# A change to a kernel

A Trainium2 kernel in raw Bass. Each change is traced through the code before it is run; then its result is given, and at the end why.

## The inputs

From the reference program:

~~~python
D_MODEL = 1024
BATCH = 1
SEQ = 512
DEPTH = 1
CHUNK = 64
Q_BLOCK = 128
N_HEADS = 8
QK_NOPE_DIM = 64
QK_ROPE_DIM = 32
V_HEAD_DIM = 64
Q_LORA_RANK = 512
KV_LORA_RANK = 256
MLA_WIDTH = N_HEADS * V_HEAD_DIM
ROPE_THETA = 10000.0
POOL_WINDOWS = (2, 4, 8, 16)
N_POOL_GROUPS = len(POOL_WINDOWS)
POOL_WIDTH = D_MODEL // 2
POOL_GROUP_DIM = POOL_WIDTH // N_POOL_GROUPS
MIX_WIDTH = MLA_WIDTH + POOL_WIDTH
IN_COLS = Q_LORA_RANK + KV_LORA_RANK + QK_ROPE_DIM + POOL_WIDTH
D_FF = 2816
LN_EPS = 1e-5
RMS_EPS = 1e-6
N_SUBLAYERS = 3
ALPHA = (2.0 * DEPTH) ** 0.25
BETA = (8.0 * DEPTH) ** -0.25
kernel_name = "hybrid_mla_multiscale_pool_macaron_deepnorm_adaln"
_drawn_inputs = setup_inputs
def setup_inputs(seed: int = 0) -> dict:
    key = jax.random.key(seed)
    ks = jax.random.split(key, 24)
    f32 = jnp.float32
    def nrm(k, shape, scale):
        return jax.random.normal(k, shape, f32) * scale
    x = jax.random.normal(ks[0], (BATCH, SEQ, D_MODEL), f32)
    c = jax.random.normal(ks[1], (BATCH, D_MODEL), f32)
    offsets = jax.random.randint(ks[2], (BATCH, 1), 0, 1024, dtype=jnp.int32)
    positions = offsets + jnp.arange(SEQ, dtype=jnp.int32)[None, :]
    return {
        'x': x,
        'c': c,
        'positions': positions,
        'ln_in_g': 1.0 + nrm(ks[3], (D_MODEL,), 0.02),
        'ln_in_b': nrm(ks[4], (D_MODEL,), 0.02),
        'w_ada': nrm(ks[5], (DEPTH, D_MODEL, N_SUBLAYERS * 3 * D_MODEL), 0.5 * D_MODEL ** -0.5),
        'b_ada': nrm(ks[6], (DEPTH, N_SUBLAYERS * 3 * D_MODEL), 0.02),
        'ffn1_w_in': nrm(ks[7], (DEPTH, D_MODEL, 2 * D_FF), D_MODEL ** -0.5),
        'ffn1_w_out': nrm(ks[8], (DEPTH, D_FF, D_MODEL), BETA * D_FF ** -0.5),
        'w_in': nrm(ks[9], (DEPTH, D_MODEL, IN_COLS), D_MODEL ** -0.5),
        'q_norm_g': 1.0 + nrm(ks[10], (DEPTH, Q_LORA_RANK), 0.02),
        'kv_norm_g': 1.0 + nrm(ks[11], (DEPTH, KV_LORA_RANK), 0.02),
        'w_uq': nrm(ks[12], (DEPTH, Q_LORA_RANK, N_HEADS * (QK_NOPE_DIM + QK_ROPE_DIM)), Q_LORA_RANK ** -0.5),
        'w_ukv': nrm(ks[13], (DEPTH, KV_LORA_RANK, N_HEADS * (QK_NOPE_DIM + V_HEAD_DIM)), KV_LORA_RANK ** -0.5),
        'pool_w': nrm(ks[14], (DEPTH, N_POOL_GROUPS, POOL_GROUP_DIM, POOL_GROUP_DIM), POOL_GROUP_DIM ** -0.5),
        'pool_b': nrm(ks[15], (DEPTH, N_POOL_GROUPS, POOL_GROUP_DIM), 0.02),
        'pool_scale': 1.0 + nrm(ks[16], (DEPTH, POOL_WIDTH), 0.02),
        'w_out': nrm(ks[17], (DEPTH, MIX_WIDTH, D_MODEL), BETA * MIX_WIDTH ** -0.5),
        'ffn2_w_in': nrm(ks[18], (DEPTH, D_MODEL, 2 * D_FF), D_MODEL ** -0.5),
        'ffn2_w_out': nrm(ks[19], (DEPTH, D_FF, D_MODEL), BETA * D_FF ** -0.5),
        'post_ln_g': 1.0 + nrm(ks[20], (DEPTH, N_SUBLAYERS, D_MODEL), 0.02),
        'post_ln_b': nrm(ks[21], (DEPTH, N_SUBLAYERS, D_MODEL), 0.02),
    }
def setup_inputs(seed=0):
    import zlib
    import numpy as np
    out = dict(_drawn_inputs(seed))
    spreads = {}
    factors = {'ln_in_g': 3.003,
     'ln_in_b': 2.864,
     'b_ada': 5.94,
     'q_norm_g': 8.0,
     'kv_norm_g': 8.0,
     'w_uq': 5.049,
     'pool_b': 8.0,
     'pool_scale': 8.0}
    for name, (base, spread) in spreads.items():
        noise = np.random.default_rng([zlib.crc32(name.encode()), seed]).standard_normal(out[name].shape)
        drawn = base * np.exp(spread * noise) if base else spread * noise
        out[name] = __import__('jax').numpy.asarray(drawn.astype(out[name].dtype))
    for name, factor in factors.items():
        out[name] = (out[name] * factor).astype(out[name].dtype)
    return out
~~~

## The kernel

This version passes the check below. Parts that the changes do not touch are left out, as marked.

~~~python
import math
from contextlib import ExitStack
import numpy as np
import concourse.bass as bass
from concourse import mybir
P = 128
TOK = 512
D = 1024
KD = D // P
D_FF = 2816
FT = D_FF // P
HEADS, NOPE, ROPE, VDIM = 8, 64, 32, 64
QR, KVR = 512, 256
KQ, KKV = QR // P, KVR // P
WINDOWS = (2, 4, 8, 16)
NPG = len(WINDOWS)
PADW = 16
CHUNK = 64
# ... lines 19 to 24 stand in the diff
LEAD = 3
# ... lines 26 to 31 stand in the diff
DOWN = DPM * KD
N_PROJ = 2 + 1 + KQ + NPG
MIX = N_PROJ + 1 + 1 + HEADS // 2 + KD
F1 = 0
F1_DOWN = F1 + UP
MX = F1_DOWN + DOWN
U_KNOPE = MX + N_PROJ
U_V = U_KNOPE + 1
U_UQ = U_V + 1
# ... lines 41 to 45 left out
C_LNG = 0
C_LNB = C_LNG + 4 * KD
C_BADA = C_LNB + 4 * KD
C_QG = C_BADA + 9 * KD
# ... lines 50 to 53 left out
C_SIGN = C_FREQ + 1
C_RCNT = C_SIGN + 1
C_ID = C_RCNT + PADW
COLS = C_ID + P
ADA = 9 * KD
# ... lines 59 to 92 left out
def split_next(base, i):
    if base != F1:
        return base + i + LEAD
    if i < SLOTS:
        return EARLY + i
    return i + LEAD if i + LEAD >= EARLY + SLOTS else None
def up_bank(f, t):
    if f == 0:
        return 2 * t if t < EARLY // 2 else 2 * ((t - EARLY // 2) % 2)
# ... lines 102 to 107 left out
def build(nc, xT, wunits, ada_w, c_rows, pos_rows, cols_dram, pool_w, outT):
    F32, F32R, BF16, I32 = (mybir.dt.float32, mybir.dt.float32r, mybir.dt.bfloat16, mybir.dt.int32)
    ALU, ACT, AX = mybir.AluOpType, mybir.ActivationFunctionType, mybir.AxisListType
    ADD, SUB, MUL = ALU.add, ALU.subtract, ALU.mult
    with ExitStack() as ctx:
        def sb(name, shape, dt=F32, where=ctx):
            return where.enter_context(nc.sbuf_tensor(name, shape, dt))
        def sem(name):
            return ctx.enter_context(nc.semaphore(name))
        cols = sb("cols", [P, COLS])
        mod = sb("mod", [P, ADA])
        modb = sb("modb", [P, ADA])
# ... lines 120 to 123 left out
        h_hi = sb("h_hi", [P, KD, TOK], F32R)
        h_lo = sb("h_lo", [P, KD, TOK], F32R)
        x = sb("x", [P, KD, TOK])
# ... lines 127 to 129 left out
        act_t = sb("act_t", [P, 2, TOK])
        s_sum = sb("s_sum", [P, TOK])
        q_sum = sb("q_sum", [P, TOK])
        sq = sb("sq", [P, 2, TOK])
        var = sb("var", [P, TOK])
        y0 = sb("y0", [P, TOK])
        tmp = sb("tmp", [P, TOK])
        rstd = sb("rstd", [P, TOK])
        shift = sb("shift", [P, TOK])
        scale1 = sb("scale1", [P, 3, KD])
        G = sb("G", [P, 3, KD])
# ... lines 141 to 148 stand in the diff
        ident = cols[:, C_ID:C_ID + P]
        def parts(n, lo, hi):
            if SLOTS <= n < EARLY:
                return w_hi_early[:, n - SLOTS, lo:hi], w_lo_early[:, n - SLOTS, lo:hi]
            return w_hi[:, w_slot(n), lo:hi], w_lo[:, w_slot(n), lo:hi]
        with ExitStack() as start:
            ada_first = sb("ada_first", [P, FIRST_RING, D], F32, start)
# ... lines 156 to 162 stand in the diff
            trstd = sb("trstd", [P, QB], F32, start)
            tshift = sb("tshift", [P, QB], F32, start)
        ffn_ctx = ExitStack()
        a_hi1 = sb("a_hi1", [P, FT, TOK], F32R, ffn_ctx)
        a_lo1 = sb("a_lo1", [P, FT, TOK], F32R, ffn_ctx)
        c_act = sb("c_act", [P, D], F32, ffn_ctx)
# ... lines 169 to 171 left out
        cqn_hi = sb("cqn_hi", [P, KQ, TOK], F32R, mix_ctx)
        cqn_lo = sb("cqn_lo", [P, KQ, TOK], F32R, mix_ctx)
        ckvn_hi = sb("ckvn_hi", [P, KKV, TOK], F32R, mix_ctx)
        ckvn_lo = sb("ckvn_lo", [P, KKV, TOK], F32R, mix_ctx)
        ckv = sb("ckv", [P, KKV, TOK], F32, mix_ctx)
        cq = sb("cq", [P, KQ, TOK], F32, mix_ctx)
        u = sb("u", [P, NPG, PADW + TOK], F32, mix_ctx)
        wsum = sb("wsum", [P, 2, PADW + TOK], F32, mix_ctx)
        Q = sb("Q", [P, HEADS, TOK], F32, mix_ctx)
        K = sb("K", [P, HEADS, TOK], F32, mix_ctx)
        V = sb("V", [P, QB, HEADS * VDIM], F32, mix_ctx)
        pt_even = sb("pt_even", [P, QB, TOK], F32, mix_ctx)
        poolw = sb("poolw", [P, NPG * P], F32, mix_ctx)
        nmax = sb("nmax", [P, HEADS * QB], F32, mix_ctx)
        psums = sb("psums", [P, HEADS * QB], F32, mix_ctx)
        pinv = sb("pinv", [P, HEADS * QB], F32, mix_ctx)
        mix_ctx.close()
        ffn_ctx = ExitStack()
        a_hi2 = sb("a_hi2", [P, FT, TOK], F32R, ffn_ctx)
        a_lo2 = sb("a_lo2", [P, FT, TOK], F32R, ffn_ctx)
        ffn_ctx.close()
        prob = cq
        PT = [pt_even[:, :, :], u[:, :, PADW:PADW + TOK]]
        kr = V[:, 1, :]
        rope_t = tmp
        pos_i = V[:, 0, :].bitcast(I32)
        ang, turns, k1, k2, r1, r2, r3 = (Q[:, j, :] for j in range(7))
        bank = [ctx.enter_context(nc.psum_tensor(f"bank{b}", [P, TOK], F32)) for b in range(8)]
        Y0, MEAN, SQR = 4, 6, 7
        s_cols, s_pos = sem("cols_loaded"), sem("pos_loaded")
        s_c, s_poolw = sem("c_loaded"), sem("poolw_loaded")
        s_x = [sem(f"x_loaded{i}") for i in range(X_LOADS)]
        s_ada1 = [sem(f"ada_first_loaded{i}") for i in range(FIRST_RING)]
        s_raw = [sem(f"raw_loaded{i}") for i in range(SLOTS)]
        s_ada = [sem(f"ada_loaded{i}") for i in range(2)]
        s_adadone = sem("ada_tiles_done")
        s_cact = sem("c_act_ready")
        s_ones, s_pad = sem("ones_ready"), sem("pad_ready")
        s_hi, s_lo = sem("w_hi_done"), sem("w_lo_done")
        s_used = sem("units_used")
        s_col = sem("derived_columns")
        s_out = sem("out_stored")
        s_bn, s_tv = sem("x_stats"), sem("x_root")
# ... lines 215 to 221 stand in the diff
        s_cc = [sem(f"shift_copied{p}") for p in range(4)]
        s_xs = [sem(f"x_shifted{p}") for p in range(4)]
        s_acc = [sem(f"sums_done{p}") for p in range(4)]
        s_st = [sem(f"stats_done{p}") for p in range(4)]
        s_rq = [sem(f"root_act{p}") for p in range(4)]
        s_rv = [sem(f"root_dve{p}") for p in range(4)]
        s_nx = [sem(f"normal_steps{p}") for p in range(4)]
        s_hf = [sem(f"h_full{p}") for p in range(4)]
        s_hh = [sem(f"h_hi_done{p}") for p in range(4)]
        s_hl = [sem(f"h_lo_done{p}") for p in range(4)]
# ... lines 232 to 256 left out
        T_Q = T_V + QB
        T_PL = T_Q + HEADS
        T_END = T_PL + NPG
        BY = (["a"] * 2 + ["d"] + ["a"] * KQ + ["d"] * NPG + ["ad"] * (HEADS // 2) + ["a"] * QB
# ... lines 261 to 277 left out
        def res_done(p):
            return (s_res[p], KD) if p else (s_tfree, KD)
        def attn_steps():
            n = HEADS * QB
            for k in range(n + 6):
                yield (k, k if k < n else None, k - 1 if 0 <= k - 1 < n else None,
                       k - 3 if 0 <= k - 3 < n else None,
                       (k - 4) // QB if (k - 4) % QB == QB - 1 and 0 <= k - 4 < n else None,
                       (k - 5) // QB if (k - 5) % QB == QB - 1 and 0 <= k - 5 < n else None)
        @block.sync
        def _(sp):
            sp.dma_start(cols[:], cols_dram).then_inc(s_cols, 16)
# ... lines 290 to 293 left out
            sp.dma_start(c_act[:], c_rows).then_inc(s_c, 16)
            def unit(n):
                slot, width = n % SLOTS, unit_width(n)
                if n >= SLOTS:
                    sp.wait_ge(s_lo, n - SLOTS + 1)
                sp.dma_start(raw[:, slot, 0:width], wunits[n][:, 0:width]).then_inc(s_raw[slot], 16)
            def ada(a):
                if a >= 2:
# ... lines 302 to 315 stand in the diff
                unit(n)
            for i in range(RING_TILES - 2):
                if split_next(F1, i) is not None:
                    unit(split_next(F1, i) + SLOTS)
                ada(i + 2)
            for n in range(split_next(F1, RING_TILES - 3) + SLOTS + 1, MX + SLOTS + LEAD):
                unit(n)
            sp.wait_ge(s_adadone, ADA)
# ... lines 324 to 326 left out
            for n in range(MX + SLOTS + LEAD, UNITS):
                unit(n)
            for m in range(KD):
                sp.wait_ge(s_hh[3], m + 1)
# ... lines 331 to 333 left out
        def _(pe):
            mm = nc.tensor.matmul
            def mm3(out, lhs, rhs, first, last):
                (lh, ll), (rh, rl) = lhs, rhs
                mm(out, lh, rh, start=first, stop=False)
                mm(out, lh, rl, start=False, stop=False)
                return mm(out, ll, rh, start=False, stop=last)
            def w(n, col):
                return parts(n, col, col + P)
            def h(k):
                return h_hi[:, k, :], h_lo[:, k, :]
            def first_units(base, p):
                for j in range(3):
                    pe.wait_ge(s_lo, base + j + 1)
                for k in range(KD):
                    pe.wait_ge(s_hh[p], k + 1)
                    for j in range(3):
                        wh, wl = w(base + j, k * P)
                        mm(bank[j][:], wh, h_hi[:, k, :], start=k == 0, stop=False)
                        mm(bank[j][:], wl, h_hi[:, k, :], start=False, stop=False)
                    pe.wait_ge(s_hl[p], k + 1)
                    for j in range(3):
                        wh, _ = w(base + j, k * P)
                        last = mm(bank[j][:], wh, h_lo[:, k, :], start=False, stop=k == KD - 1)
                        if k == KD - 1:
                            last.then_inc(s_used, 1)
            def whole_unit(n, out):
                for k in range(KD):
                    last = mm3(out, w(n, k * P), h(k), k == 0, k == KD - 1)
                last.then_inc(s_used, 1)
            def up(base, f, t, halves=range(2)):
                for j in halves:
                    n = base + 2 * t + j
                    pe.wait_ge(s_lo, n + 1)
                    if j == 0 and t >= 2:
                        pe.wait_ge(s_prod[f], t - 2 if f == 0 and t < EARLY // 2 + 2 else t - 1)
                    whole_unit(n, bank[up_bank(f, t) + j][:])
            def transpose_x(k):
                if k >= 2:
                    pe.wait_ge(s_tfree, k - 1)
                for t in range(QB):
                    last = nc.tensor.transpose(bank[6 + k % 2][:, t * P:(t + 1) * P],
                                               x_tok[:, t, k * P:(k + 1) * P], ident)
                last.then_inc(s_tp, 1)
            def early_units():
                pe.wait_ge(s_cols, 16)
                for k in range(KD):
                    if k % (KD // X_LOADS) == 0:
                        pe.wait_ge(s_x[k * X_LOADS // KD], 16)
# ... lines 383 to 395 stand in the diff
                            mm3(bank[k][:], w(k, kk * P), h(kk), kk == 0, False)
                    pe.wait_ge(s_hh[0], k + 1)
                    for j in range(min(k + 1, EARLY)):
# ... lines 399 to 412 stand in the diff
                mm(bank[MEAN][:], ones_t[:], x[:, 0, :], start=True, stop=True).then_inc(s_cm[p], 1)
            def stats_begin(p):
                pe.wait_ge(s_acc[p], 2 * (KD - 2))
                mm(bank[MEAN][:], ones_d[:], s_sum[:], start=True, stop=False)
                mm(bank[SQR][:], ones_d[:], q_sum[:], start=True, stop=False)
            def stats_end(p):
                pe.wait_ge(s_e[p], KD)
                mm(bank[MEAN][:], ones_d[:], x[:, KD - 1, :], start=False, stop=True).then_inc(s_st[p], 1)
                pe.wait_ge(s_sq[p], KD)
                mm(bank[SQR][:], ones_d[:], sq[:, (KD - 1) % 2, :], start=False, stop=True)\
                    .then_inc(s_st[p], 1)
            def down_tile(base, per, p, rhs, k_last, m, ready):
                y = bank[Y0 + m % 2][:]
                for j in range(per):
# ... lines 427 to 430 left out
                    for kk in range(k_last if j == per - 1 else KD):
# ... lines 432 to 438 left out
                        last = mm3(y, w(n, kk * P), rhs(k), k == 0,
                                   j == per - 1 and kk == k_last - 1)
                    last.then_inc(s_used, 1)
# ... lines 442 to 445 left out
            def ffn(base, f, p, a_hi, a_lo):
                if f == 0:
                    early_units()
                    for t in range(EARLY // 2, FT):
# ... lines 450 to 463 left out
            for t in range(3, N_PROJ):
# ... lines 465 to 468 left out
                if t == 4:
                    pe.wait_ge(s_msum, 1)
                    mm(bank[MEAN][:], ones_t[:], s_sum[:], start=True, stop=True).then_inc(s_mst, 1)
                if t == 7:
                    pe.wait_ge(s_msum, KQ)
                    mm(bank[SQR][:], ones_t[:], q_sum[:], start=True, stop=True).then_inc(s_mst, 1)
            pe.wait_ge(s_lo, U_KNOPE + 1)
            pe.wait_ge(s_ll, KKV)
            for j in range(HEADS // 2):
                t = T_KN + j
                emptied(pe, t - 4)
                for k in range(KKV):
                    last = mm3(bank[t % 4][:], w(U_KNOPE, (k * 4 + j) * P),
                               (ckvn_hi[:, k, :], ckvn_lo[:, k, :]), k == 0, k == KKV - 1)
                last.then_inc(s_used if j == HEADS // 2 - 1 else s_grp, 1)
            pe.wait_ge(s_lo, U_V + 1)
            for j in range(QB):
                t = T_V + j
                emptied(pe, t - 4)
                for k in range(KKV):
                    c0 = k * HEADS * VDIM
                    last = mm3(bank[t % 4][:],
# ... lines 491 to 493 left out
                last.then_inc(s_used if j == QB - 1 else s_grp, 1)
            for hd in range(HEADS):
# ... lines 496 to 499 left out
                for k in range(KQ):
                    last = mm3(bank[t % 4][:], w(U_UQ + hd // 2, (hd % 2 * KQ + k) * P),
                               (cqn_hi[:, k, :], cqn_lo[:, k, :]), k == 0, k == KQ - 1)
                last.then_inc(s_used if hd % 2 else s_grp, 1)
# ... lines 504 to 512 left out
            for step, k, _, kt, hv, _ in attn_steps():
# ... lines 514 to 520 left out
                if kt is not None:
# ... lines 522 to 528 left out
                    for j in range(i + 1):
                        last = nc.tensor.transpose(out[:, j * P:(j + 1) * P],
                                                   prob[:, kt % 3, j * P:(j + 1) * P], ident)
                    last.then_inc(s_t, 1)
                if hv is not None:
                    pe.wait_ge(s_te, QB * (hv + 1))
# ... lines 535 to 537 left out
                    for j in range(QB):
                        last = mm(bank[hv // 2 % 2][r0:r0 + VDIM, j * P:],
                                  V[:, j, hv * VDIM:(hv + 1) * VDIM], PT[hv % 2][:, j, j * P:],
                                  start=j == 0, stop=j == QB - 1)
                    last.then_inc(s_pv, 1)
# ... lines 543 to 545 left out
        def act_hi(act, n):
            slot, width = n % SLOTS, unit_width(n)
            act.wait_ge(s_raw[slot], 16 * (n // SLOTS + 1))
            if n >= EARLY:
                act.wait_ge(s_used, w_before(n))
            nc.scalar.activation(parts(n, 0, width)[0], raw[:, slot, 0:width], ACT.Copy)\
                .then_inc(s_hi, 1)
        def dve_lo(dve, n):
# ... lines 554 to 556 left out
            nc.vector.tensor_tensor(lo, raw[:, slot, 0:width], hi.bitcast(F32), SUB).then_inc(s_lo, 1)
        @block.scalar
        def _(act):
            fn = nc.scalar.activation
            def root(p, mean_at):
                act.wait_ge(s_st[p], mean_at)
                fn(tmp[:], bank[MEAN][:], ACT.Square).then_inc(s_rq[p], 1)
                act.wait_ge(s_rv[p], 1)
                fn(y0[:], var[:], ACT.Ln).then_inc(s_rq[p], 1)
                act.wait_ge(s_rq[p], 2)
                fn(y0[:], y0[:], ACT.Exp, scale=-0.5).then_inc(s_rq[p], 1)
            def preload(n, func):
                act.wait_ge(s_ones, 3)
                fn(unused[:, n:n + 1], halfpi[:], func)
            def h_split(p):
                for m in range(KD):
                    act.wait_ge(s_hf[p], m + 1)
                    fn(h_hi[:, m, :], act_t[:, m % 2, :], ACT.Copy).then_inc(s_hh[p], 1)
            def square(p, m):
                if m == 0:
                    return
                if m == 1:
                    act.wait_ge(s_xs[p], 1)
                    fn(q_sum[:], x[:, 0, :], ACT.Square).then_inc(s_sq[p], 1)
# ... lines 581 to 583 left out
                fn(sq[:, m % 2, :], x[:, m, :], ACT.Square).then_inc(s_sq[p], 1)
            def up(base, f, a_hi):
                for t in range(FT + 1):
                    if t < FT and split_next(base, 2 * t) is not None:
                        act_hi(act, split_next(base, 2 * t))
                    if t >= 1:
                        act.wait_ge(s_prod[f], t)
                        fn(a_hi[:, t - 1, :], act_t[:, (t - 1) % 2, :], ACT.Copy).then_inc(s_ah[f], 1)
                    if t < FT:
# ... lines 593 to 595 left out
                        fn(act_t[:, t % 2, :], bank[up_bank(f, t)][:], ACT.Silu).then_inc(s_silu[f], 1)
                        if split_next(base, 2 * t + 1) is not None:
                            act_hi(act, split_next(base, 2 * t + 1))
            def ffn(base, f, p, a_hi):
                up(base, f, a_hi)
                for m in range(KD):
                    for j in range(DPM):
                        n = base + UP + DPM * m + j + LEAD
                        if j == DPM - 1 and m < KD - 1:
                            square(p, m)
                        if n < UNITS:
                            act_hi(act, n)
                preload(2 + f, ACT.Ln)
                square(p, KD - 1)
# ... lines 610 to 636 stand in the diff
                act.wait_ge(s_used, MX + t + 1)
                fn(dst, bank[t % 4][:], ACT.Copy)
                fn(sq_dst, bank[t % 4][:], ACT.Square).then_inc(s_eva, 1)
                act_hi(act, MX + t + LEAD)
            def rms_root(which):
                act.wait_ge(s_mv, 4 * which + 1)
                fn(y0[:], var[:], ACT.Ln).then_inc(s_ma, 1)
                act.wait_ge(s_ma, 2 * which + 1)
                fn(y0[:], y0[:], ACT.Exp, scale=-0.5).then_inc(s_ma, 1)
            latent(0, ckv[:, 0, :], s_sum[:])
            latent(1, ckv[:, 1, :], sq[:, 0, :])
            act_hi(act, MX + 2 + LEAD)
# ... lines 649 to 653 left out
            for j in range(KKV):
                act.wait_ge(s_full, j + 1)
                fn(ckvn_hi[:, j, :], ckv[:, j, :], ACT.Copy).then_inc(s_lh, 1)
            act.wait_ge(s_msum, 2)
            latent(6, cq[:, 3, :], sq[:, 1, :])
            act_hi(act, MX + 7 + LEAD)
            rms_root(1)
            for j in range(KQ):
                act.wait_ge(s_full, KKV + j + 1)
                fn(cqn_hi[:, j, :], cq[:, j, :], ACT.Copy).then_inc(s_lh, 1)
            act_hi(act, MX + 8 + LEAD)
            act_hi(act, MX + 9 + LEAD)
            act_hi(act, MX + 10 + LEAD)
            for j in range(HEADS // 2):
                t = T_KN + j
                group_ready(act, t)
                fn(K[0:NOPE, 2 * j, :], bank[t % 4][0:NOPE, :], ACT.Copy).then_inc(s_eva, 1)
            act_hi(act, U_KNOPE + LEAD)
            act.wait_ge(s_rope, ROPE_STEPS)
            fn(rope_t[64:96, :], r1[64:96, :], ACT.Abs).then_inc(s_ropet, 1)
            act.wait_ge(s_ropet, 1)
            act.wait_ge(s_cols, 16)
            fn(rope_t[64:96, :], rope_t[64:96, :], ACT.Sin, scale=-1.0,
               bias=halfpi[64:96, :]).then_inc(s_ropet, 1)
            fn(rope_t[96:128, :], r1[96:128, :], ACT.Sin,
               scale=cols[96:128, C_SIGN:C_SIGN + 1]).then_inc(s_ropet, 1)
            for j in range(QB):
# ... lines 681 to 684 left out
                fn(V[:, j, :], bank[t % 4][:], ACT.Copy).then_inc(s_eva, 1)
# ... lines 686 to 688 left out
            for hd in range(HEADS):
                t = T_Q + hd
                group_ready(act, t)
                fn(Q[0:NOPE, hd, :], bank[t % 4][0:NOPE, :], ACT.Copy).then_inc(s_eva, 1)
                if hd % 2:
                    act_hi(act, U_UQ + hd // 2 + LEAD)
            for g in range(NPG):
                act.wait_ge(s_evd, sum("d" in b for b in BY[:T_PL + g + 1]))
                fn(h_hi[:, HEADS // 2 + g, :], act_t[:, g % 2, :], ACT.Copy).then_inc(s_ph, 1)
            for step, k, _, kt, _, hm in attn_steps():
                if k is not None:
# ... lines 700 to 703 left out
                    fn(prob[:, k % 3, 0:(i + 1) * P], bank[4 + k % 3][:, 0:(i + 1) * P], ACT.Exp,
                       bias=nmax[:, k:k + 1], accum_out=psums[:, k:k + 1]).then_inc(s_exp, 1)
                if kt is not None:
# ... lines 707 to 710 left out
                    fn(PT[hd % 2][:, 0:i + 1, i * P:(i + 1) * P],
                       bank[7 if kt % 2 == 0 else 3][:, 0:(i + 1) * P]
                       .rearrange("p (j n) -> p j n", n=P), ACT.Copy).then_inc(s_te, 1)
                if hm is not None:
                    act.wait_ge(s_pv, hm + 1)
                    r0 = VDIM * (hm % 2)
                    fn(h_hi[r0:r0 + VDIM, hm // 2, :], bank[hm // 2 % 2][r0:r0 + VDIM, :],
                       ACT.Copy).then_inc(s_mh, 1)
            for m in range(KD):
                act_hi(act, U_OUT + m + LEAD)
# ... lines 721 to 727 left out
            for m in range(KD):
                act.wait_ge(s_nx[3], 2 * m + 2)
                fn(x[:, m, :], x[:, m, :], ACT.Identity, scale=cols[:, C_LNG + 3 * KD + m:C_LNG + 3 * KD + m + 1],
                   bias=cols[:, C_LNB + 3 * KD + m:C_LNB + 3 * KD + m + 1]).then_inc(s_hh[3], 1)
        @block.vector
        def _(dve):
            tt, ts, stt, cp = (nc.vector.tensor_tensor, nc.vector.tensor_scalar,
                               nc.vector.scalar_tensor_tensor, nc.vector.tensor_copy)
            junk_ring = var[:].bitcast(BF16)
            junks = [var[:].bitcast(BF16), tmp[:].bitcast(BF16)]
            def ada(slot_ap, loaded, t, prev_done, junk=junk_ring):
                dve.wait_ge(*loaded)
                if prev_done is not None:
                    dve.wait_ge(s_adadone, prev_done)
                stt(junk, slot_ap, 1.0, c_act[:], MUL, MUL, accum_out=mod[:, t:t + 1])\
                    .then_inc(s_adadone, 1)
            def ada_ring_tile(a):
                ada(ada_ring[:, a % 2, :], (s_ada[a % 2], 16 * (a // 2 + 1)), ADA_FIRST + a, ADA_FIRST + a)
            ncol = [0]
            def col(ins):
                ins.then_inc(s_col, 1)
                ncol[0] += 1
                dve.wait_ge(s_col, ncol[0])
            def c8(c):
                return cols[:, c:c + KD]
            def add_bias(a, b):
                col(tt(modb[:, a:b], mod[:, a:b], cols[:, C_BADA + a:C_BADA + b], ADD))
            def derive_in(s):
                sh, sc = 3 * KD * s, 3 * KD * s + KD
                add_bias(sh, sh + 2 * KD)
                col(ts(scale1[:, s, :], modb[:, sc:sc + KD], 1.0, None, ADD))
# ... lines 759 to 774 stand in the diff
                stt(tmp[:], tmp[:], -0.5, var[:], MUL, MUL).then_inc(s_rv[p], 1)
                dve.wait_ge(s_rv[p], 3)
                stt(rstd[:], tmp[:], 1.5, y0[:], ADD, MUL).then_inc(s_rv[p], 1)
                dve.wait_ge(s_rv[p], 4)
                stt(shift[:], bank[MEAN][:], -1.0, rstd[:], MUL, MUL).then_inc(s_rv[p], 1)
            def h_full(p, m):
                dve.wait_ge(s_nx[p], 2 * m + 2)
                if m >= 2:
                    dve.wait_ge(s_hl[p], m - 1)
                ts(act_t[:, m % 2, :], x[:, m, :], G[:, p, m:m + 1], B[:, p, m:m + 1], MUL, ADD)\
                    .then_inc(s_hf[p], 1)
            def normalise(p, h_too=True):
                dve.wait_ge(s_rv[p], 4)
                def a(m):
                    tt(x[:, m, :], x[:, m, :], rstd[:], MUL).then_inc(s_nx[p], 1)
                def b(m):
                    if m == 0:
                        dve.wait_ge(s_rv[p], 5)
                    dve.wait_ge(s_nx[p], 2 * m + 1)
                    tt(x[:, m, :], x[:, m, :], shift[:], ADD).then_inc(s_nx[p], 1)
# ... lines 795 to 801 left out
            def residual(p, m, ready_at):
# ... lines 803 to 810 left out
                stt(x[:, m, :], bank[Y0 + m % 2][:], gate[:, p - 1, m:m + 1], x[:, m, :], MUL, ADD)\
                    .then_inc(s_e[p], 1)
            def product(base, f, t):
                dve.wait_ge(s_silu[f], t + 1)
                dve.wait_ge(s_used, base + 2 * t + 2)
                tt(act_t[:, t % 2, :], act_t[:, t % 2, :], bank[up_bank(f, t) + 1][:], MUL)\
                    .then_inc(s_prod[f], 1)
            def ffn(base, f, p):
# ... lines 819 to 827 left out
                if f == 0:
                    dve.wait_ge(s_adadone, ADA_FIRST + 2 * FT)
# ... lines 830 to 832 left out
                for m in range(KD):
# ... lines 834 to 841 left out
                            ada_ring_tile(a)
                    if f == 0 and m == KD - 3:
                        dve.wait_ge(s_adadone, ADA)
                        derive_in(2)
                        derive_gate(2)
# ... lines 847 to 860 stand in the diff
                nroot[0] += 1
                dve.wait_ge(s_tv, nroot[0])
            rt(ts(tvar[:], meanvar[:, :, 1], LN_EPS, None, ADD))
            rt(ts(ttmp[:].bitcast(I32), tvar[:].bitcast(I32), 1, None, ALU.logical_shift_right))
            rt(ts(trstd[:].bitcast(I32), ttmp[:].bitcast(I32), -1.0, float(ROOT_MAGIC), MUL, ADD))
            for i in range(ROOT_NEWTON):
                rt(tt(ttmp[:], trstd[:], trstd[:], MUL))
                rt(stt(ttmp[:], ttmp[:], -0.5, tvar[:], MUL, MUL))
# ... lines 869 to 886 stand in the diff
            def lo_after(n):
                dve_lo(dve, n + LEAD)
            def rms_newton(which, src, scale):
                dve.wait_ge(s_mst, which + 1)
                b = 4 * which
                ts(var[:], src, scale, RMS_EPS, MUL, ADD).then_inc(s_mv, 1)
                dve.wait_ge(s_ma, 2 * which + 2)
                tt(tmp[:], y0[:], y0[:], MUL).then_inc(s_mv, 1)
                dve.wait_ge(s_mv, b + 2)
                stt(tmp[:], tmp[:], -0.5, var[:], MUL, MUL).then_inc(s_mv, 1)
                dve.wait_ge(s_mv, b + 3)
                stt(rstd[:], tmp[:], 1.5, y0[:], ADD, MUL).then_inc(s_mv, 1)
# ... lines 899 to 907 left out
            def nearest(dst, src, scale):
                rp(ts(dst, src, scale, MAGIC, MUL, ADD))
                rp(ts(dst, dst, -MAGIC, None, ADD))
            def reduce_angle(r):
                nearest(turns, r, 1.0 / (2.0 * math.pi))
                for part in TWO_PI_PARTS:
                    rp(stt(r, turns, -part, r, MUL, ADD))
            def rope_angles():
                dve.wait_ge(s_pos, 16)
                rp(cp(ang, pos_i))
                rp(ts(ang, ang, cols[:, C_FREQ:C_FREQ + 1], None, MUL))
                nearest(k1, ang, 2.0 ** -12)
                rp(stt(r1, k1, -2.0 ** 12, ang, MUL, ADD))
                nearest(k2, k1, 2.0 ** -10)
                rp(stt(k1, k2, -2.0 ** 10, k1, MUL, ADD))
            def rope_high_parts():
                rp(ts(r2, k1, PI12_PARTS[0], None, MUL))
                reduce_angle(r2)
                rp(stt(r2, k1, PI12_PARTS[1], r2, MUL, ADD))
                rp(ts(r3, k2, PI22_PARTS[0], None, MUL))
                reduce_angle(r3)
                rp(stt(r3, k2, PI22_PARTS[1], r3, MUL, ADD))
            def rope_sum():
                rp(tt(r1, r1, r2, ADD))
                rp(tt(r1, r1, r3, ADD))
                reduce_angle(r1)
                rp(ts(r1, r1, PI_CLAMP, -PI_CLAMP, ALU.min, ALU.max))
# ... lines 935 to 956 left out
            for j in range(KQ):
                stt(cq[:, j, :], cq[:, j, :], qg[:, j:j + 1], rstd[:], MUL, MUL).then_inc(s_full, 1)
# ... lines 959 to 970 left out
            tt(kr[64:128, :], kr[64:128, :], rope_t[64:128, :], MUL).then_inc(s_krp, 1)
            dve.wait_ge(s_krp, 1)
            cp(act_t[64:96, 0, :], kr[96:128, :]).then_inc(s_krp, 1)
            dve.wait_ge(s_krp, 2)
            tt(act_t[64:96, 1, :], act_t[64:96, 0, :], kr[64:96, :], ADD).then_inc(s_krp, 1)
            lo_after(U_V)
            for hd in range(HEADS):
# ... lines 978 to 984 left out
                tt(Q[64:96, hd, :], b[64:96, :], rope_t[64:96, :], MUL).then_inc(s_qp, 1)
                tt(act_t[64:96, hd % 2, :], b[96:128, :], rope_t[96:128, :], MUL).then_inc(s_evd, 1)
                if hd % 2:
                    lo_after(U_UQ + hd // 2)
            for g in range(NPG):
# ... lines 990 to 995 left out
                ts(act_t[:, g % 2, :], bank[t % 4][:], cols[:, C_PB + g:C_PB + g + 1],
                   cols[:, C_PS + g:C_PS + g + 1], ADD, MUL).then_inc(s_evd, 1)
            for step, k, kn, _, _, hm in attn_steps():
                if k is not None:
                    i = k % QB
# ... lines 1001 to 1006 left out
                if kn is not None:
                    i = kn % QB
# ... lines 1009 to 1012 left out
                    ts(pr, pr, pinv[:, kn:kn + 1], None, MUL).then_inc(s_p, 1)
                if hm is not None:
                    dve.wait_ge(s_mh, hm + 1)
                    r0 = VDIM * (hm % 2)
                    tt(h_lo[r0:r0 + VDIM, hm // 2, :], bank[hm // 2 % 2][r0:r0 + VDIM, :],
                       h_hi[r0:r0 + VDIM, hm // 2, :].bitcast(F32), SUB).then_inc(s_ml, 1)
            for m in range(KD):
                lo_after(U_OUT + m)
                residual(2, m, U_OUT + m + 1)
            root(2, 2)
            normalise(2)
            ffn(F2, 1, 3)
# ... lines 1025 to 1043 stand in the diff
                    .then_inc(s_hl[p], 1)
            def h_split(p):
# ... lines 1046 to 1052 stand in the diff
                tt(a_lo[:, t, :], act_t[:, t % 2, :], a_hi[:, t, :].bitcast(F32), SUB)\
                    .then_inc(s_al[f], 1)
            def sums(p):
                pool.wait_ge(s_cc[p], 1)
                pool.wait_ge(*res_done(p - 1))
                for m in range(KD):
                    tt(x[:, m, :], x[:, m, :], shift[:], SUB).then_inc(s_xs[p], 1)
                for m in range(1, KD - 1):
                    pool.wait_ge(s_e[p], m + 1)
                    if m == 1:
                        pool.wait_ge(s_xs[p], 1)
                        tt(s_sum[:], x[:, 0, :], x[:, 1, :], ADD).then_inc(s_acc[p], 1)
                    else:
                        pool.wait_ge(s_acc[p], 2 * m - 2)
                        tt(s_sum[:], s_sum[:], x[:, m, :], ADD).then_inc(s_acc[p], 1)
                    pool.wait_ge(s_sq[p], m + 1)
                    tt(q_sum[:], q_sum[:], sq[:, m % 2, :], ADD).then_inc(s_acc[p], 1)
            def ffn(f, p, a_hi, a_lo):
                for t in range(FT):
                    a_split(f, a_hi, a_lo, t)
                sums(p)
            nc.gpsimd.memset(ones_t[:], 1.0 / P).then_inc(s_ones, 1)
# ... lines 1075 to 1085 stand in the diff
            nc.gpsimd.memset(u[:, :, 0:PADW], 0.0).then_inc(s_pad, 1)
            pool.wait_ge(s_eva, 2)
            tt(s_sum[:], s_sum[:], sq[:, 0, :], ADD).then_inc(s_msum, 1)
            pool.wait_ge(s_eva, 4)
            tt(q_sum[:], q_sum[:], sq[:, 1, :], ADD).then_inc(s_msum, 1)
            for j in range(KKV):
                pool.wait_ge(s_lh, j + 1)
                tt(ckvn_lo[:, j, :], ckv[:, j, :], ckvn_hi[:, j, :].bitcast(F32), SUB)\
                    .then_inc(s_ll, 1)
            for j in (2, 3):
                pool.wait_ge(s_eva, 3 + j)
                pool.wait_ge(s_msum, j)
                tt(q_sum[:], q_sum[:], sq[:, j % 2, :], ADD).then_inc(s_msum, 1)
# ... lines 1099 to 1103 left out
            def windows(g):
                pool.wait_ge(s_pad, 1)
                pool.wait_ge(s_evd, 2 + g)
                src, end = u[:, g, :], PADW + TOK
                for d in range(g + 1):
                    s, dst = 1 << d, wsum[:, d % 2, :]
                    win(tt(dst[:, 2 * s - 1:end], src[:, 2 * s - 1:end], src[:, s - 1:end - s], ADD))
                    src = dst
                wn, mean = WINDOWS[g], wsum[:, (g + 1) % 2, :]
                win(ts(mean[:, PADW:], src[:, PADW:], 1.0 / wn, 0.0, MUL, ADD))
                win(tt(mean[:, PADW:PADW + wn], src[:, PADW:PADW + wn],
                       cols[:, C_RCNT:C_RCNT + wn], MUL))
                win(tt(u[:, g, PADW:], mean[:, PADW:], u[:, g, PADW:], SUB))
                assert nwin[0] == POOLED[g]
            windows(0)
            for j in range(KQ):
                pool.wait_ge(s_lh, KKV + j + 1)
                tt(cqn_lo[:, j, :], cq[:, j, :], cqn_hi[:, j, :].bitcast(F32), SUB).then_inc(s_ll, 1)
            for g in range(1, NPG):
                windows(g)
            for hd in range(HEADS):
                pool.wait_ge(s_evd, sum("d" in b for b in BY[:T_Q + hd + 1]))
                tt(Q[64:96, hd, :], Q[64:96, hd, :], act_t[64:96, hd % 2, :], ADD).then_inc(s_q, 1)
            for g in range(NPG):
                pool.wait_ge(s_ph, g + 1)
                tt(h_lo[:, HEADS // 2 + g, :], act_t[:, g % 2, :],
                   h_hi[:, HEADS // 2 + g, :].bitcast(F32), SUB).then_inc(s_pl, 1)
# ... lines 1131 to 1133 left out
def kernel(**inputs):
# ... lines 1135 to 1170 left out
    cols = np.concatenate([
# ... lines 1172 to 1191 left out
~~~

## The check

Each version is built for the chip and then run in the instruction-level simulator with its race detector on. The run must end, and the outputs must be finite and agree with the reference within bounds. A version can fail by a data race, a semaphore race, a deadlock, NaN or inf, wrong values, a read of memory that it has not written, or a refusal by the build. The simulator fills memory that was never written with NaN and refuses most reads of bytes that still belong to an earlier tile.

## Change 1, to the kernel above

~~~diff
--- before.py
+++ after.py
@@ -19,6 +19,7 @@
 QB = TOK // P
 ALPHA = 2.0 ** 0.25
 LN_EPS, RMS_EPS = 1e-5, 1e-6
+SUM_EPS = LN_EPS / ALPHA ** 2
 SM_SCALE = (NOPE + ROPE) ** -0.5
 MASKED = -3.0e38
 SLOTS = 4
@@ -26,6 +27,7 @@
 EARLY = 6
 FIRST_RING = 12
 X_LOADS = 4
+BN_PARTS = 4
 UNIT = KD * P
 UP = 2 * FT
 DPM = 3
@@ -141,8 +143,9 @@
         B0 = scale1
         B = sb("B", [P, 3, KD])
         gate = sb("gate", [P, 3, KD])
-        ag = sb("ag", [P, 3, KD])
-        ab = sb("ab", [P, 3, KD])
+        mod_pair = sb("mod_pair", [P, KD, 2])
+        bias_pair = sb("bias_pair", [P, KD, 2])
+        first_col = sb("first_col", [P, KD, 2])
         ones_t = sb("ones_t", [P, P])
         ones_d = sb("ones_d", [P, P])
         margin = sb("margin", [P, 16])
@@ -156,7 +159,7 @@
             x_tok = sb("x_tok", [P, QB, D], F32, start)
             w_hi_early = sb("w_hi_early", [P, EARLY - SLOTS, UNIT], F32R, start)
             w_lo_early = sb("w_lo_early", [P, EARLY - SLOTS, UNIT], F32R, start)
-            bn6 = sb("bn6", [P, QB, 2, 6], F32, start)
+            bn6 = sb("bn6", [P, QB, BN_PARTS, 6], F32, start)
             meanvar = sb("meanvar", [P, QB, 2], F32, start)
             tvar = sb("tvar", [P, QB], F32, start)
             ttmp = sb("ttmp", [P, QB], F32, start)
@@ -215,7 +218,7 @@
         s_xna, s_xnd = sem("x_normal_act"), sem("x_normal_dve")
         s_tok = sem("x_token_major")
         s_tp, s_tfree = sem("x_transposed"), sem("x_copied")
-        s_fc, s_agb = sem("first_columns"), sem("residual_columns")
+        s_fc, s_bp = sem("first_columns"), sem("bias_pairs")
         s_e = [sem(f"e_done{p}") for p in range(4)]
         s_sq = [sem(f"sq_done{p}") for p in range(4)]
         s_cm = [sem(f"tile0_mean{p}") for p in range(4)]
@@ -302,14 +305,14 @@
                     sp.wait_ge(s_adadone, ADA_FIRST + a - 1)
                 sp.dma_start(ada_ring[:, a % 2, :], ada_w[ADA_FIRST + a]).then_inc(s_ada[a % 2], 16)
             for k in range(KD):
+                if k < EARLY:
+                    unit(k)
                 for i, t in enumerate((KD + k, k)):
                     a = 2 * k + i
                     if a >= FIRST_RING:
                         sp.wait_ge(s_adadone, a - FIRST_RING + 1)
                     sp.dma_start(ada_first[:, a % FIRST_RING, :], ada_w[t])\
                         .then_inc(s_ada1[a % FIRST_RING], 16)
-                if k < EARLY:
-                    unit(k)
             for a in range(2):
                 ada(a)
             for n in range(EARLY, EARLY + SLOTS):
@@ -383,13 +386,16 @@
                     for t in range(QB):
                         last = nc.tensor.transpose(bank[2 * t + k // 4][:, k % 4 * P:(k % 4 + 1) * P],
                                                    x[:, k, t * P:(t + 1) * P], ident)
-                        if k % 4 == 3:
+                        if k % 2 == 1:
                             last.then_inc(s_tok, 1)
                 pe.wait_ge(s_xna, QB)
-                pe.wait_ge(s_xnd, QB)
-                transpose_x(0)
-                transpose_x(1)
+                for k in range(KD // 2):
+                    transpose_x(k)
                 for k in range(KD - 1):
+                    if k:
+                        pe.wait_ge(s_hl[0], k)
+                        for j in range(min(k, EARLY)):
+                            mm(bank[j][:], w(j, (k - 1) * P)[0], h_lo[:, k - 1, :], start=False, stop=False)
                     if k < EARLY:
                         pe.wait_ge(s_lo, k + 1)
                         for kk in range(k):
@@ -399,14 +405,13 @@
                         wh, wl = w(j, k * P)
                         mm(bank[j][:], wh, h_hi[:, k, :], start=k == 0, stop=False)
                         mm(bank[j][:], wl, h_hi[:, k, :], start=False, stop=False)
-                    if k + 2 < KD:
-                        transpose_x(k + 2)
-                    pe.wait_ge(s_hl[0], k + 1)
-                    for j in range(min(k + 1, EARLY)):
-                        mm(bank[j][:], w(j, k * P)[0], h_lo[:, k, :], start=False, stop=False)
-                pe.wait_ge(s_hh[0], KD)
+                    if k < KD // 2:
+                        if k == 0:
+                            pe.wait_ge(s_xna, 2 * QB)
+                        transpose_x(k + KD // 2)
                 pe.wait_ge(s_hl[0], KD)
                 for j in range(EARLY):
+                    mm(bank[j][:], w(j, (KD - 2) * P)[0], h_lo[:, KD - 2, :], start=False, stop=False)
                     mm3(bank[j][:], w(j, (KD - 1) * P), h(KD - 1), False, True).then_inc(s_used, 1)
             def shift_mean(p):
                 pe.wait_ge(s_e[p], 1)
@@ -610,27 +615,35 @@
                 root(p, 1)
             act.wait_ge(s_c, 16)
             fn(c_act[:], c_act[:], ACT.Silu).then_inc(s_cact, 1)
+            act_hi(act, 0)
+            def normal(t, i):
+                fn(x_tok[:, t, i * TOK:(i + 1) * TOK], bank[2 * t + i][:], ACT.Identity,
+                   scale=trstd[:, t:t + 1], bias=tshift[:, t:t + 1]).then_inc(s_xna, 1)
+            def affine(k):
+                act.wait_ge(s_tp, k + 1)
+                fn(x[:, k, :], bank[6 + k % 2][:], ACT.Identity, scale=cols[:, C_LNG + k:C_LNG + k + 1],
+                   bias=cols[:, C_LNB + k:C_LNB + k + 1]).then_inc(s_tfree, 1)
             act.wait_ge(s_tv, ROOT_STEPS)
-            for t in (0, 2):
-                for i in range(2):
-                    fn(x_tok[:, t, i * TOK:(i + 1) * TOK], bank[2 * t + i][:], ACT.Identity,
-                       scale=trstd[:, t:t + 1], bias=tshift[:, t:t + 1]).then_inc(s_xna, 1)
-            act_hi(act, 0)
+            for t in range(QB):
+                normal(t, 0)
+            affine(0)
+            affine(1)
             for k in range(KD):
-                b = bank[6 + k % 2]
-                act.wait_ge(s_tp, k + 1)
-                act.wait_ge(s_fc, 4 * k + 4)
+                act.wait_ge(s_fc, k + 1)
+                act.wait_ge(s_tfree, k + 1)
                 if k >= 2:
                     act.wait_ge(s_hl[0], k - 1)
-                fn(act_t[:, k % 2, :], b[:], ACT.Identity, scale=G[:, 0, k:k + 1],
-                   bias=B[:, 0, k:k + 1]).then_inc(s_hf[0], 1)
+                fn(act_t[:, k % 2, :], x[:, k, :], ACT.Identity, scale=first_col[:, k, 0:1],
+                   bias=first_col[:, k, 1:2]).then_inc(s_hf[0], 1)
                 act.wait_ge(s_hf[0], k + 1)
                 fn(h_hi[:, k, :], act_t[:, k % 2, :], ACT.Copy).then_inc(s_hh[0], 1)
-                act.wait_ge(s_agb, 2)
-                fn(x[:, k, :], b[:], ACT.Identity, scale=ag[:, 0, k:k + 1],
-                   bias=ab[:, 0, k:k + 1]).then_inc(s_tfree, 1)
                 if k + 1 < EARLY:
                     act_hi(act, k + 1)
+                if k < 2:
+                    normal(2 * k, 1)
+                    normal(2 * k + 1, 1)
+                if k + 2 < KD:
+                    affine(k + 2)
             ffn(F1, 0, 1, a_hi1)
             h_split(1)
             def latent(t, dst, sq_dst):
@@ -759,16 +772,14 @@
                 col(tt(G[:, s, :], scale1[:, s, :], c8(C_LNG + s * KD), MUL))
                 col(tt(B0[:, s, :], scale1[:, s, :], c8(C_LNB + s * KD), MUL))
                 col(tt(B[:, s, :], B0[:, s, :], modb[:, sh:sh + KD], ADD))
-                col(ts(ag[:, s, :], c8(C_LNG + s * KD), ALPHA, None, MUL))
-                col(ts(ab[:, s, :], c8(C_LNB + s * KD), ALPHA, None, MUL))
             def derive_gate(s):
                 g = 3 * KD * s + 2 * KD
                 add_bias(g, g + KD)
-                col(ts(gate[:, s, :], modb[:, g:g + KD], 1.0 if s == 1 else 0.5, None, MUL))
+                col(ts(gate[:, s, :], modb[:, g:g + KD], (1.0 if s == 1 else 0.5) / ALPHA, None, MUL))
             def root(p, both_at):
                 dve.wait_ge(s_st[p], both_at)
                 dve.wait_ge(s_rq[p], 1)
-                stt(var[:], bank[SQR][:], LN_EPS, tmp[:], ADD, SUB).then_inc(s_rv[p], 1)
+                stt(var[:], bank[SQR][:], SUM_EPS, tmp[:], ADD, SUB).then_inc(s_rv[p], 1)
                 dve.wait_ge(s_rq[p], 3)
                 tt(tmp[:], y0[:], y0[:], MUL).then_inc(s_rv[p], 1)
                 dve.wait_ge(s_rv[p], 2)
@@ -847,14 +858,16 @@
                 residual(p, KD - 1, base + UP + DPM * KD)
                 root(p, 2)
                 normalise(p, h_too=p < 3)
-            for i in range(2):
+            for i in range(BN_PARTS):
                 for t in range(QB):
+                    n = TOK // 2
                     dve.wait_ge(s_tok, QB * i + t + 1)
-                    nc.vector.bn_stats(bn6[:, t, i, :], bank[2 * t + i][:]).then_inc(s_bn, 1)
+                    nc.vector.bn_stats(bn6[:, t, i, :], bank[2 * t + i // 2][:, i % 2 * n:(i % 2 + 1) * n])\
+                        .then_inc(s_bn, 1)
             for t in range(QB):
-                dve.wait_ge(s_bn, QB + t + 1)
+                dve.wait_ge(s_bn, (BN_PARTS - 1) * QB + t + 1)
                 nc.vector.bn_aggr(meanvar[:, t, :], bn6[:, t, :, :]).then_inc(s_bn, 1)
-            dve.wait_ge(s_bn, 3 * QB)
+            dve.wait_ge(s_bn, (BN_PARTS + 1) * QB)
             nroot = [0]
             def rt(ins):
                 ins.then_inc(s_tv, 1)
@@ -869,18 +882,26 @@
                 rt(stt(trstd[:], ttmp[:], 1.5, trstd[:], ADD, MUL))
             rt(stt(tshift[:], meanvar[:, :, 0], -1.0, trstd[:], MUL, MUL))
             assert nroot[0] == ROOT_STEPS
-            for t in (1, 3):
+            dve.wait_ge(s_cact, 1)
+            def first_low(k):
+                dve.wait_ge(s_hh[0], k + 1)
+                tt(h_lo[:, k, :], act_t[:, k % 2, :], h_hi[:, k, :].bitcast(F32), SUB).then_inc(s_hl[0], 1)
+            dve.wait_ge(s_bp, 2)
+            for k in range(KD):
                 for i in range(2):
-                    ts(x_tok[:, t, i * TOK:(i + 1) * TOK], bank[2 * t + i][:], trstd[:, t:t + 1],
-                       tshift[:, t:t + 1], MUL, ADD).then_inc(s_xnd, 1)
-            dve.wait_ge(s_cact, 1)
-            for k in range(KD):
-                for i, t in enumerate((KD + k, k)):
                     a = 2 * k + i
-                    ada(ada_first[:, a % FIRST_RING, :], (s_ada1[a % FIRST_RING], 16 * (a // FIRST_RING + 1)),
-                        t, a - 1 if a >= 2 else None, junks[a % 2])
+                    dve.wait_ge(s_ada1[a % FIRST_RING], 16 * (a // FIRST_RING + 1))
+                    if a >= 2:
+                        dve.wait_ge(s_adadone, a - 1)
+                    stt(junks[a % 2], ada_first[:, a % FIRST_RING, :], 1.0, c_act[:], MUL, MUL,
+                        accum_out=mod_pair[:, k, i:i + 1]).then_inc(s_adadone, 1)
+                dve.wait_ge(s_adadone, 2 * k + 2)
+                tt(first_col[:, k, :], mod_pair[:, k, :], bias_pair[:, k, :], ADD).then_inc(s_fc, 1)
                 if k < EARLY:
                     dve_lo(dve, k)
+                if k:
+                    first_low(k - 1)
+            first_low(KD - 1)
             dve.wait_ge(s_cols, 16)
             col(ts(qg[:], cols[:, C_QG:C_QG + KQ], SM_SCALE, None, MUL))
             ffn(F1, 0, 1)
@@ -1025,19 +1046,6 @@
         @block.gpsimd
         def _(pool):
             tt, ts = nc.gpsimd.tensor_tensor, nc.gpsimd.tensor_scalar
-            def first_columns(k):
-                c0, done = 4 * k, s_fc
-                sc, sh = KD + k, k
-                pool.wait_ge(s_adadone, 2 * k + 2)
-                ts(scale1[:, 0, k:k + 1], mod[:, sc:sc + 1], 1.0, cols[:, C_BADA + sc:C_BADA + sc + 1],
-                    ADD, ADD).then_inc(done, 1)
-                tt(modb[:, sh:sh + 1], mod[:, sh:sh + 1], cols[:, C_BADA + sh:C_BADA + sh + 1], ADD)\
-                    .then_inc(done, 1)
-                pool.wait_ge(done, c0 + 2)
-                tt(G[:, 0, k:k + 1], scale1[:, 0, k:k + 1], cols[:, C_LNG + k:C_LNG + k + 1], MUL)\
-                    .then_inc(done, 1)
-                ts(B[:, 0, k:k + 1], scale1[:, 0, k:k + 1], cols[:, C_LNB + k:C_LNB + k + 1],
-                    modb[:, sh:sh + 1], MUL, ADD).then_inc(done, 1)
             def h_low(p, m):
                 pool.wait_ge(s_hh[p], m + 1)
                 tt(h_lo[:, m, :], act_t[:, m % 2, :], h_hi[:, m, :].bitcast(F32), SUB)\
@@ -1046,7 +1054,9 @@
                 for m in range(KD):
                     h_low(p, m)
                 for m in range(KD):
-                    ts(x[:, m, :], x[:, m, :], ag[:, p, m:m + 1], ab[:, p, m:m + 1], MUL, ADD)\
+                    c = p * KD + m
+                    ts(x[:, m, :], x[:, m, :], cols[:, C_LNG + c:C_LNG + c + 1],
+                       cols[:, C_LNB + c:C_LNB + c + 1], MUL, ADD)\
                         .then_inc(s_res[p], 1)
             def a_split(f, a_hi, a_lo, t):
                 pool.wait_ge(s_ah[f], t + 1)
@@ -1075,11 +1085,8 @@
             nc.gpsimd.memset(ones_d[:], 1.0 / D).then_inc(s_ones, 1)
             nc.gpsimd.memset(halfpi[:], math.pi / 2).then_inc(s_ones, 1)
             pool.wait_ge(s_cols, 16)
-            ts(ag[:, 0, :], cols[:, C_LNG:C_LNG + KD], ALPHA, 0.0, MUL, ADD).then_inc(s_agb, 1)
-            ts(ab[:, 0, :], cols[:, C_LNB:C_LNB + KD], ALPHA, 0.0, MUL, ADD).then_inc(s_agb, 1)
-            for k in range(KD):
-                first_columns(k)
-                h_low(0, k)
+            ts(bias_pair[:, :, 0], cols[:, C_BADA + KD:C_BADA + 2 * KD], 1.0, 0.0, ADD, ADD).then_inc(s_bp, 1)
+            ts(bias_pair[:, :, 1], cols[:, C_BADA:C_BADA + KD], 1.0, 0.0, MUL, ADD).then_inc(s_bp, 1)
             ffn(0, 1, a_hi1, a_lo1)
             h_split(1)
             pool.wait_ge(s_hl[1], KD)
~~~

### Trace

**Step 1. The hunks in order.**
- Constants: `SUM_EPS`, `BN_PARTS = 4`.
- SBUF: `ag` and `ab` (2 × 24 floats) go. `mod_pair`, `bias_pair` and `first_col` (3 × 16 floats) come. `bn6` grows by 48 floats.
- Semaphores: `s_agb` becomes `s_bp`.
- SP: `unit(k)` moves ahead of the two ada loads.
- PE: `s_tok` fires at odd k. The wait `s_xnd` goes. Four `transpose_x` calls run before the k loop, and low-part matmuls run one trip late.
- ACT: `normal(t, i)` reads banks 2t+i, and `affine(k)` reads banks 6 and 7. `act_t` is now made from `x`.
- DVE: `ag`/`ab` go from `derive_in`, the gate is divided by ALPHA, and SUM_EPS is used. There are four bn parts. The first columns and `first_low` move here.
- Pool: `first_columns` and the first `h_low` go, `h_split` scales from `cols`, and `bias_pair` is built.

**Step 2. Residual scale.** The sum was ALPHA·LN + g·y and is now LN + (g/ALPHA)·y, smaller by ALPHA. Variance shrinks by ALPHA², and `SUM_EPS = LN_EPS / ALPHA ** 2` shrinks with it, so the normalised value is unchanged. The pool index `c = p * KD + m` matches `c8(C_LNG + s * KD)` with s = p. The algebra holds.

**Step 3. First columns.** `enumerate((KD + k, k))` on SP puts the scale row at i = 0 and the shift row at i = 1. `bias_pair[:, :, 0]` is b + 1.0 + 0.0 from the scale bias columns, and `[:, :, 1]` is the shift bias. `first_col` is therefore (1 + scale, shift), applied to the affine output in `x`. DVE waits `s_bp` ≥ 2, and the sum waits `s_adadone` ≥ 2k+2. The columns `mod[:, 0:16]` are no longer written. The printed readers are `add_bias` for later sublayers; calls in left-out lines cannot be seen.

**Step 4. DVE and ACT progress.**
- Trip k = 0: DVE gives `s_fc` 1 and then needs `act_hi(0)`, which ACT issued earlier. ACT makes `act_t` slot 0 and `h_hi`, then `act_hi(1)`.
- DVE k = 1: `s_fc` 2, `dve_lo(1)`, `first_low(0)` gives `s_hl` 1.
- ACT k = 2 waits `s_hl` ≥ 1, which DVE reaches in trip 1.
- Last: `first_low(7)` needs `s_hh` 8; ACT k = 7 needs `s_hl` ≥ 6, made in DVE trip 6.
- The ada ring on SP at a = 12 waits `s_adadone` ≥ 1.
No cycle appears here.

**Step 5. The token-major statistics.** Now `if k % 2 == 1: last.then_inc(s_tok, 1)`. After k = 1, `s_tok` is 1..4 for t = 0..3, with columns 0–255 of banks 0, 2, 4, 6 filled. DVE part i = 0 waits `QB * 0 + t + 1` and reads `bank[2 * t][:, 0:256]`. The data is right: k = 3 gives 8, k = 5 gives 12, k = 7 gives 16, each matching its part.

Can PE be in that bank at the time? At k = 2, PE waits only `s_x[1]`, a DMA, then writes `bank[2 * t][:, 0 + 256:384]`: same bank, all four quadrants. No PE wait names `s_bn`. The Trainium skill's PSUM page says accesses by two engines to one bank and quadrant collide even at disjoint columns. The same happens for i = 2 against k = 6, 7 in banks 1, 3, 5, 7. Before the change, the increment came at `k % 4 == 3`, when the bank had received its last write. This is an unordered bank conflict, possible whenever `s_x[1]` has arrived early.

**Step 6. Normalise and transpose back.** ACT order is normal(0,0), (1,0), (2,0), (3,0), which read banks 0, 2, 4, 6 and bring `s_xna` to 4. Then come affine(0) and affine(1). Only inside the loop come normal(0,1), normal(1,1) at k = 0 and normal(2,1), normal(3,1) at k = 1, reading banks 1, 3, 5, 7.

PE waits `s_xna` ≥ QB = 4, then runs `transpose_x(0..3)`. The source for k = 0..3 is `x_tok[:, t, k*P:...]`, columns 0–511, which i = 0 wrote; that part is sound.

Targets are `bank[6 + k % 2]`: k = 0 → 6, whose contents normal(3,0) has taken. k = 1 → 7. Has bank 7 been taken? It holds t = 3, i = 1, because 2·3 + 1 = 7. Its reader is normal(3,1), in ACT trip k = 1, which raises `s_xna` to 8. PE has only asked for 4, and `transpose_x(1)` has no wait since k < 2. So PE overwrites bank 7 first.

**Step 7. Is that ordered, and what follows?** affine(1) waits `s_tp` ≥ 2 ahead of normal(3,1) on ACT, so transpose_x(1)'s write comes before that read on every schedule: token block 3, features 512–1023, is lost, and normal(3,1) normalises feature block 1 instead. That alone gives wrong values.

Next is `transpose_x(3)`, also bank 7. Its wait is `s_tfree` ≥ 2, given by affine(1). normal(3,1) follows affine(1) and the k = 0 trip on ACT. After `s_tfree` = 2, PE may write bank 7 at once, while ACT's read of the same bank waits on `s_fc` 2 and other things. PE's `s_xna` ≥ 8 wait comes only in trip k = 0, after all four early transposes. No semaphore orders this write against this read in either direction: a race on identical bytes.

**Step 8. Other banks.** Banks 1, 3, 5 are first rewritten by matmuls of units j = 1, 3, 5, from trip k = 1 on, after `pe.wait_ge(s_xna, 2 * QB)` in trip 0. Bank 0 in trip 0 was taken by normal(0,0). `transpose_x(4..7)` read `x_tok` columns written by i = 1, covered by the same wait. Can that wait hang? ACT reaches 8 in trip 1, needing `s_fc` 2 and `s_tfree` 2 and nothing PE makes later; affine(2) needs `s_tp` 3, which is already issued. No hang.

**Step 9. Late low matmuls.** Trip k waits `s_hl` ≥ k and adds block k-1 for units below min(k, 6). The catch-up for a new unit covers kk < k with `mm3`. After trip 6, block 6's low part is added for all six, and block 7 by `mm3`. The dropped `s_hh[0]` ≥ KD is implied by `s_hl[0]` ≥ KD, since first_low waits on `s_hh`. Every term is added once.

**Step 10. Operands.** Pool touches only SBUF. The `bn_stats` parts are 256 wide and equal, so aggregation is even. The SBUF sum cannot be formed from the printed lines, and the growth is 192 bytes. No refusal is visible.

**Step 11. Weighing.** Bank 7 carries both a certain overwrite (Step 7, wrong numbers) and an unordered write and read: `transpose_x(3)` against normal(3,1). Step 5 adds earlier unordered use of one bank by PE and DVE. With the race detector on, the unordered accesses come well before any output is compared. The forecast is a data race; wrong values stand second, should the detector stay silent.

Verdict before the run: it fails with a data race (chance of passing: 3 in 100).

### Result

The version failed with a data race.

~~~text
PsumBankConflict: PSUM bank conflict (core 0): PE WRITE(bank0) and the earlier DVE READ(bank0) both use PSUM bank 0, partitions 0-31, and nothing orders them: the earlier instruction is DVE instruction #1 and engine PE is only synchronized with DVE instructions through #0.
Prior Instruction I-6206 : DVE BNStats wait:S[x_token_major]>=1 out=[dt.float32@bn6_set:[[96, 128], [1, 6]]] in=[dt.float32@bank0_set:[[512, 128], [1, 256]]]  update:S[x_stats]++1
Current Instruction I-541 :  PE Matmult wait:S[x_loaded1]>=16 out=[dt.float32@bank0_set+256:[[512, 128], [1, 128]]] in=[dt.float32@cols_set+168:[[296, 128], [1, 128]], dt.float32@x_set+1024:[[4096, 128], [1, 128]]] start_tensor_calc=True stop_tensor_calc=True is_transpose=True tile_size=(128, 128) tile_position=(0, 0) 
  Fil
~~~

## Trying a fix

Step 5 found it: DVE #1, `BNStats` on bank 0 columns 0-255, meets I-541, the k = 2 transpose at offset 256 gated only by `x_loaded1`. Completed banks must gate the statistics. Steps 6 and 7 found the bank 7 fault, mended too: normal(3, 1) must precede transpose_x(1).

~~~diff
--- before.py
+++ after.py
@@ -387,7 +387,7 @@
                         last = nc.tensor.transpose(bank[2 * t + k // 4][:, k % 4 * P:(k % 4 + 1) * P],
                                                    x[:, k, t * P:(t + 1) * P], ident)
-                        if k % 2 == 1:
+                        if k % 4 == 3:
                             last.then_inc(s_tok, 1)
-                pe.wait_ge(s_xna, QB)
+                pe.wait_ge(s_xna, QB + 1)
                 for k in range(KD // 2):
                     transpose_x(k)
@@ -627,4 +627,5 @@
             for t in range(QB):
                 normal(t, 0)
+            normal(3, 1)
             affine(0)
             affine(1)
@@ -642,5 +643,6 @@
                 if k < 2:
                     normal(2 * k, 1)
-                    normal(2 * k + 1, 1)
+                    if k == 0:
+                        normal(1, 1)
                 if k + 2 < KD:
                     affine(k + 2)
@@ -862,5 +864,5 @@
                 for t in range(QB):
                     n = TOK // 2
-                    dve.wait_ge(s_tok, QB * i + t + 1)
+                    dve.wait_ge(s_tok, QB * (i // 2) + t + 1)
                     nc.vector.bn_stats(bn6[:, t, i, :], bank[2 * t + i // 2][:, i % 2 * n:(i % 2 + 1) * n])\
                         .then_inc(s_bn, 1)
~~~

`s_tok` ends at 8, and parts 0-1 and 2-3 wait for their bank's last write. Count 5 of `s_xna` is normal(3, 1), so bank 7 is free before transpose_x(1). The eight normal calls remain distinct, and the wait for 8 still ends. The four bn parts stay. The remaining risk is in left-out readers of changed columns or in the SBUF total; a pass is likely. Chance of passing: 85 in 100.

The patched version passed the check.

The pass confirms the five edits together; the bank 7 edits had no run of their own, and the patched version was not run on a chip. The patch cures both faults. It gives up the early start: statistics wait for four blocks per bank again, though the four parts stay. "Completed banks must gate the statistics" is too strong: a PE wait on `s_bn` before the next write to the bank would also order the pair.

## Why change 1 failed

The rule is per bank and quadrant, so disjoint columns give no protection; the message applies it, and the Trainium skill's PSUM page states it. Before the change, `if k % 4 == 3` protected the read, because a bank's last transpose came before its increment.

For bank 7 the rule is that the first overwrite needs a wait that covers the bank's last reader.

A chip can be harmed too (not run): by that page, overlapping accesses raise `PSUM_COLLISION`, and readers mostly get wrong data.

The trace in hindsight. The forecast was right. Step 5 decided it, and the result confirms its first pair.

Step 7's "normalises feature block 1 instead" is too definite. `transpose_x(3)` may also reach bank 7 first, as that step's second paragraph shows, so normal(3,1) reads block 1, block 3 or a mix. The overwrite itself is certain from the code; no run shows it.

Step 3 left other readers of `mod[:, 0:16]` to left-out lines. The pass of the patched version, which keeps those columns unwritten, speaks against such a reader.

To carry over. When a change signals a reader after part of a PSUM bank is filled, check whether any later write to the same bank and quadrant has nothing that orders it against the reader; disjoint columns do not help. When transposes reuse banks, match each first overwrite with the wait that covers the bank's last reader.
